# A change to a kernel

A Trainium2 kernel in raw Bass. Each change is traced through the code before it is run; then its result is given, and at the end why.

## The inputs

From the reference program:

~~~python
D_MODEL = 1024
BATCH = 1
SEQ = 256
DEPTH = 1
GRID_W = 64
CTX_LEN = 256
N_MIXERS = 2
MIXER_NA = 0
MIXER_CONV = 1
N_HEADS = 16
HEAD_DIM = D_MODEL // N_HEADS
WIN_ROWS = 8
WIN_COLS = 16
CONV_WIDTH = 31
N_EXPERTS = 32
TOP_K = 4
D_EXPERT = D_MODEL
SWIGLU_LIMIT = 7.0
SWIGLU_ALPHA = 1.702
EXPERT_BLOCK = 256
NORM_EPS = 1e-6
kernel_name = "hybrid_natten_conformer_moe_diffusion_block"
_drawn_inputs = setup_inputs
def setup_inputs(seed: int = 0) -> dict:
    key = jax.random.key(seed)
    ks = jax.random.split(key, 24)
    d, e, f = D_MODEL, N_EXPERTS, D_EXPERT
    n_na = len(range(MIXER_NA, DEPTH, N_MIXERS))
    n_conv = len(range(MIXER_CONV, DEPTH, N_MIXERS))
    nrm = lambda k, shp, s: jax.random.normal(k, shp, jnp.float32) * s
    return {
        'x': nrm(ks[0], (BATCH, SEQ, d), 1.0),
        'c': nrm(ks[1], (BATCH, d), 1.0),
        'ctx': nrm(ks[2], (BATCH, CTX_LEN, d), 1.0),
        'c_ctx': nrm(ks[3], (d,), 1.0),
        'w_ada': nrm(ks[4], (DEPTH, d, 6 * d), 0.5 * d ** -0.5),
        'b_ada': nrm(ks[5], (DEPTH, 6 * d), 0.01),
        'norm_g': 1.0 + nrm(ks[6], (DEPTH, 4, d), 0.1),
        'w_qkv': nrm(ks[7], (n_na, d, 3 * d), d ** -0.5),
        'w_o': nrm(ks[8], (n_na, d, d), d ** -0.5),
        'rpb': nrm(ks[9], (n_na, N_HEADS, 2 * WIN_ROWS - 1, 2 * WIN_COLS - 1), 0.1),
        'w_pw1': nrm(ks[10], (n_conv, d, 2 * d), d ** -0.5),
        'b_pw1': nrm(ks[11], (n_conv, 2 * d), 0.01),
        'w_dw': nrm(ks[12], (n_conv, CONV_WIDTH, d), CONV_WIDTH ** -0.5),
        'b_dw': nrm(ks[13], (n_conv, d), 0.01),
        'cn_g': 1.0 + nrm(ks[14], (n_conv, d), 0.1),
        'cn_b': nrm(ks[15], (n_conv, d), 0.01),
        'w_pw2': nrm(ks[16], (n_conv, d, d), d ** -0.5),
        'b_pw2': nrm(ks[17], (n_conv, d), 0.01),
        'w_router': nrm(ks[18], (DEPTH, d, e), d ** -0.5),
        'b_router': nrm(ks[19], (DEPTH, e), 0.01),
        'w_gu': nrm(ks[20], (DEPTH, e, d, 2 * f), d ** -0.5),
        'b_gu': nrm(ks[21], (DEPTH, e, 2 * f), 0.01),
        'w_down': nrm(ks[22], (DEPTH, e, f, d), f ** -0.5),
        'b_down': nrm(ks[23], (DEPTH, e, d), 0.01),
    }
def setup_inputs(seed=0):
    import zlib
    import numpy as np
    out = dict(_drawn_inputs(seed))
    spreads = {}
    factors = {'rpb': 3.64, 'b_router': 2.826, 'b_gu': 8.0, 'b_down': 8.0}
    for name, (base, spread) in spreads.items():
        noise = np.random.default_rng([zlib.crc32(name.encode()), seed]).standard_normal(out[name].shape)
        drawn = base * np.exp(spread * noise) if base else spread * noise
        out[name] = __import__('jax').numpy.asarray(drawn.astype(out[name].dtype))
    for name, factor in factors.items():
        out[name] = (out[name] * factor).astype(out[name].dtype)
    return out
~~~

## The kernel

This version passes the check below. Parts that the changes do not touch are left out, as marked.

~~~python
from contextlib import ExitStack
import concourse.bass as bass
from concourse import mybir
F32 = mybir.dt.float32
BF16 = mybir.dt.bfloat16
I32 = mybir.dt.int32
U32 = mybir.dt.uint32
ALU = mybir.AluOpType
ACT = mybir.ActivationFunctionType
AX = mybir.AxisListType
P = 128
D = 1024
KC = D // P
SEQ = 256
CTX = 256
TT = SEQ // P
TA = (SEQ + CTX) // P
KEYS = SEQ + CTX
HEADS = 16
HD = D // HEADS
GRID_W = 64
WIN_ROWS, WIN_COLS = 8, 16
RPB_R, RPB_C = 2 * WIN_ROWS - 1, 2 * WIN_COLS - 1
ROWS = SEQ // GRID_W
BROWS = ROWS + 2
E = 32
TOPK = 4
EPS = 1e-6
LIMIT = 7.0
ALPHA = 1.702
MASKED = -1e30
SLOTS = 64
BANK = 512
GU = 2 * D
UC = D // P
RING = 4
def build(nc, x, c_cols, ctx, w_ada, b_ada_cols, b_ada, norm_cols, norm_g, w_qkv, w_o, rpb,
          w_router, b_router, w_gu, b_gu, w_down, b_down, out):
    with ExitStack() as stack:
        def sb(name, shape, dt=F32):
            return stack.enter_context(nc.sbuf_tensor(name, shape, dt))
        def sem(name):
            return stack.enter_context(nc.semaphore(name))
        psum = stack.enter_context(nc.psum_tensor("psum", [P, 8, BANK], F32))
        warena = sb("warena", [P, 3 * KC * D])
        gu_slot = [warena[:, k * GU:(k + 1) * GU] for k in range(KC)]
        dn0 = KC * GU
        down_slot = [warena[:, dn0 + f * D:dn0 + (f + 1) * D] for f in range(KC)]
        ada_slot = gu_slot
        q_words = KC * BANK
        qkv_at = [dn0, dn0 + q_words] + [b * q_words for b in range(4)]
        qkv_blk = [warena[:, a:a + q_words].rearrange("p (k n) -> p k n", k=KC) for a in qkv_at]
        bias0 = 3 * KC * D - HEADS * BROWS * GRID_W
        bias = warena[:, bias0:].rearrange("p (h r w) -> p h r w", h=HEADS, r=BROWS)
        bada_rows = warena[:, bias0 - D:bias0]
        wo_sb = warena[:, 0:KC * D].rearrange("p (k n) -> p k n", k=KC)
        parena = sb("parena", [P, 14 * D])
        hT = parena[:, 0:4 * D].rearrange("p (k n) -> p k n", k=KC)
        xn = parena[:, 4 * D:8 * D].rearrange("p (t n) -> p t n", t=TA)
        kT = parena[:, 4 * D:8 * D].rearrange("p (k n) -> p k n", k=KC)
        v_sb = parena[:, 8 * D:12 * D].rearrange("p (t n) -> p t n", t=TA)
        qT = parena[:, 12 * D:14 * D].rearrange("p (k n) -> p k n", k=KC)
        oT = parena[:, 2 * D:4 * D].rearrange("p (k n) -> p k n", k=KC)
        acc = parena[:, 4 * D:6 * D].rearrange("p (t n) -> p t n", t=TT)
        h2T = parena[:, 6 * D:8 * D].rearrange("p (k n) -> p k n", k=KC)
        square = parena[:, 8 * D:9 * D]
        scaled = parena[:, 9 * D:11 * D].rearrange("p (t n) -> p t n", t=TT)
        bd_sb = parena[0:E, 11 * D:12 * D]
        eq, geq = (parena[:, 12 * D + i * 256:12 * D + (i + 1) * 256]
                   .rearrange("p (t k e) -> p t k e", t=TT, k=TOPK) for i in range(2))
        x_sb = sb("x_sb", [P, TT, D])
        h2 = sb("h2", [P, TT, D])
        ctx_sb = h2
        ring2 = h2[:].rearrange("p t n -> p (t n)")
        g2_row = sb("g2_row", [P, D])
        work = sb("work", [P, 6 * D])
        g1_row, sh2_row, a2_row = (work[:, i * D:(i + 1) * D] for i in range(3))
        ada_acc = work[:, 3 * D:4 * D]
        ada_rows = work[:, 3 * D:3 * D + BANK]
        ring = [ring2[:, 0:D], ring2[:, D:2 * D], work[:, 4 * D:5 * D], work[:, 5 * D:6 * D]]
        probs = [work[:, (3 + i) * D:(4 + i) * D].rearrange("p (t n) -> p t n", t=TT) for i in range(2)]
        probsT = [a.rearrange("p (k n) -> p k n", k=TA) for a in (work[:, 5 * D:6 * D], parena[:, 0:D])]
        xg_sb, gate_sb, up_sb, sig_sb, hid_sb, y_sb = (work[:, i * BANK:(i + 1) * BANK] for i in range(6))
        xgT, hidT = (work[:, i * BANK:(i + 1) * BANK].rearrange("p (c h s) -> p c h s", c=KC // 2, h=2)
                     for i in (6, 7))
        sel = work[:, 8 * BANK:8 * BANK + TT * SLOTS].rearrange("p (t s) -> p t s", t=TT)
        sel_gate = work[:, 9 * BANK:9 * BANK + TT * 2 * SLOTS].rearrange("p (t c s) -> p t c s", t=TT, c=2)
        selT = work[:, 10 * BANK:10 * BANK + SEQ]
        bgu_raw = ring2[0:3 * E, :]
        bgu3 = sb("bgu3", [3 * E, GU], BF16)
        expert_no = sb("expert_no", [3 * E, 1])
        pick = sb("pick", [3 * E, SLOTS], BF16)
# ... lines 93 to 96 left out
        before = sb("before", [P, P])
        ones = sb("ones", [P, P])
        slot_no = sb("slot_no", [P, SEQ])
        c_sb = sb("c_sb", [P, KC, 2])
        csig = sb("csig", [P, KC, 2])
# ... lines 102 to 104 left out
        ada = sb("ada", [P, 2 * KC, 2])
        a1 = sb("a1", [P, KC, 2])
        ss = sb("ss", [P, 12])
        var = sb("var", [P, 12])
        std = sb("std", [P, 12])
        rstd = sb("rstd", [P, 12])
        negmax = sb("negmax", [P, HEADS, TT])
        psumexp = sb("psumexp", [P, HEADS, TT])
        rsum = sb("rsum", [P, HEADS, TT])
        logits = parena[:, 13 * D + SEQ:13 * D + SEQ + TT * E].rearrange("p (t e) -> p t e", t=TT)
        top8 = sb("top8", [P, TT, 8])
        idx8 = sb("idx8", [P, TT, 8], U32)
        idxf = sb("idxf", [P, TT, 8])
        ntop = sb("ntop", [P, TT])
        e4 = sb("e4", [P, TT, TOPK])
        e4s = sb("e4s", [P, TT])
        e4r = sb("e4r", [P, TT])
        g4 = sb("g4", [P, TT, TOPK])
        member = parena[:, 13 * D + 2 * SEQ:13 * D + 2 * SEQ + TT * E].rearrange("p (t e) -> p t e", t=TT)
        gates = sb("gates", [P, TT, E])
        gatesT = parena[0:E, 13 * D:13 * D + SEQ]
        pos = sb("pos", [P, TT, E])
        nblk = sb("nblk", [1, E])
        one_row = sb("one_row", [1, E])
        cum = sb("cum", [1, E + 1])
        first_block = sb("first_block", [1, E + 1], I32)
        x_in, ctx_in, consts_in, tables_in, rows_in, bias_in, wo_in, out_done = (
            sem(n) for n in ("x_in", "ctx_in", "consts_in", "tables_in", "rows_in", "bias_in", "wo_in", "out_done"))
        ada_in = [sem(f"ada_in{k}") for k in range(KC)]
        qkv_in = [sem(f"qkv_in{b}") for b in range(6)]
        ring_in = [sem(f"ring_in{r}") for r in range(RING)]
        bada_in, bdown_in = sem("bada_in"), sem("bdown_in")
        const_ready, bias_masked = sem("const_ready"), sem("bias_masked")
        csig_ready, silu_ready = sem("csig_ready"), sem("silu_ready")
        squares, vars_ready, std_ready, rstd_ready, xn_ready = (
            sem(n) for n in ("squares", "vars_ready", "std_ready", "rstd_ready", "xn_ready"))
        ada_used, ada_ready, a1_ready = sem("ada_used"), sem("ada_ready"), sem("a1_ready")
        xT_ps, hT_dve, hT_act = sem("xT_ps"), sem("hT_dve"), sem("hT_act")
        proj_ps, proj_sb = sem("proj_ps"), sem("proj_sb")
        ada_step, ada_sum_ps, rows_ready = sem("ada_step"), sem("ada_sum_ps"), sem("rows_ready")
        scores_ps, negmax_ready, probs_ready = sem("scores_ps"), sem("negmax_ready"), sem("probs_ready")
        probsT_ps, probsT_sb, pv_ps, rsum_ready = (
            sem(n) for n in ("probsT_ps", "probsT_sb", "pv_ps", "rsum_ready"))
        oT_ready, attn_out_ps, norm_ready = sem("oT_ready"), sem("attn_out_ps"), sem("norm_ready")
        bgu_in, bgu_step, adaT_ps, ada_rows_ps, ada_rows_sb = (
            sem(n) for n in ("bgu_in", "bgu_step", "adaT_ps", "ada_rows_ps", "ada_rows_sb"))
        res_step, x1_ready, h2_ready = sem("res_step"), sem("x1_ready"), sem("h2_ready")
        h2T_ps, h2T_dve, h2T_act, logits_ps = sem("h2T_ps"), sem("h2T_dve"), sem("h2T_act"), sem("logits_ps")
        route_step = sem("route_step")
        route, top_exp, member_ready, gates_ready, pos_ps = (
            sem(n) for n in ("route", "top_exp", "member_ready", "gates_ready", "pos_ps"))
        gatesT_ps, gatesT_sb, bdown_ps, blocks_ready = (
            sem(n) for n in ("gatesT_ps", "gatesT_sb", "bdown_ps", "blocks_ready"))
        gu_in = [sem(f"gu_in{k}") for k in range(KC)]
        down_in = [sem(f"down_in{k}") for k in range(KC // 2)]
        slots_used, sel_ready, selT_ps, selT_sb = (
            sem(n) for n in ("slots_used", "sel_ready", "selT_ps", "selT_sb"))
        xg_ps, xg_sb_ready, gu_ps, swiglu, sig_ready = (
            sem(n) for n in ("xg_ps", "xg_sb_ready", "gu_ps", "swiglu", "sig_ready"))
        xgT_ps, xgT_sb, hidT_ps, hidT_sb = (sem(n) for n in ("xgT_ps", "xgT_sb", "hidT_ps", "hidT_sb"))
        y_ps, y_ready, comb_ps, comb_taken = (
            sem(n) for n in ("y_ps", "y_ready", "comb_ps", "comb_taken"))
        fin_step, fin_ready = sem("fin_step"), sem("fin_ready")
        block = stack.enter_context(nc.Block())
        N_CONST = 12
        USES = KC + KC // 2
        COUNTED = USES - 2
        XG, TURN, GATE, UP, YB, COMB, SELB = 0, 1, 2, 3, 4, 5, 7
        def expert_slot_dma(sp, s, e):
            if s < KC:
                src = w_gu[bass.ds(e, 1), s * P:(s + 1) * P, :].rearrange("o p n -> (o p) n")
                sp.dma_start(gu_slot[s], src).then_inc(gu_in[s], 16)
            else:
                f = s - KC
                src = w_down[bass.ds(e, 1), 2 * f * P:2 * (f + 1) * P, :].rearrange("o (c p) n -> (o p) c n", c=2)
                dst = warena[:, dn0 + 2 * f * D:dn0 + 2 * (f + 1) * D].rearrange("p (c n) -> p c n", c=2)
                sp.dma_start(dst, src).then_inc(down_in[f], 16)
        @block.sync
        def _(sp):
            sp.dma_start(c_sb[:], c_cols).then_inc(consts_in, 16)
            sp.dma_start(bac[:], b_ada_cols).then_inc(consts_in, 16)
            sp.dma_start(ng0[:], norm_cols).then_inc(consts_in, 16)
            sp.dma_start(x_sb[:], x[0].rearrange("(t p) n -> p t n", p=P)).then_inc(x_in, 16)
            sp.dma_start(ctx_sb[:], ctx[0].rearrange("(t p) n -> p t n", p=P)).then_inc(ctx_in, 16)
            for k in range(KC):
                sp.dma_start(ada_slot[k], w_ada[0, k * P:(k + 1) * P, 0:2 * D]).then_inc(ada_in[k], 16)
            wq = w_qkv[0].rearrange("(k p) n -> p k n", p=P)
            for b in range(6):
                if b >= 2:
                    sp.wait_ge(ada_used, 2 * (b - 1))
                sp.dma_start(qkv_blk[b], wq[:, :, b * BANK:(b + 1) * BANK]).then_inc(qkv_in[b], 16)
            sp.wait_ge(proj_ps, 8)
            for i in range(4):
                sp.dma_start(bada_rows[32 * i:32 * i + 1, :], b_ada[0:1, (2 + i) * D:(3 + i) * D]).then_inc(bada_in, 16)
            for a in range(2):
                for r in range(BROWS):
                    row = WIN_ROWS - 1 - 2 - a + r
                    src = bass.AP(tensor=rpb.tensor, offset=row * RPB_C + WIN_COLS - 1 - (GRID_W - 1),
                                  ap=[[1, GRID_W], [RPB_R * RPB_C, HEADS], [1, GRID_W]])
                    sp.dma_start(bias[GRID_W * a:GRID_W * (a + 1), :, r, :], src).then_inc(bias_in, 16)
            sp.dma_start(wr_sb[:], w_router[0].rearrange("(k p) e -> p k e", p=P)).then_inc(tables_in, 16)
            sp.dma_start(br_sb[:], b_router.to_broadcast([P, E])).then_inc(tables_in, 16)
            sp.wait_ge(proj_ps, 16)
            sp.dma_start(wo_sb, w_o[0].rearrange("(k p) n -> p k n", p=P)).then_inc(wo_in, 16)
            sp.wait_ge(proj_ps, 24)
            for s in range(4, KC):
                expert_slot_dma(sp, s, 0)
            sp.wait_ge(rows_ready, 4)
            for part in range(3):
                sp.dma_start(bgu_raw[part * E:(part + 1) * E, :], b_gu).then_inc(bgu_in, 16)
            sp.wait_ge(scores_ps, HEADS)
            for s in range(KC, USES):
                expert_slot_dma(sp, s, 0)
            sp.wait_ge(attn_out_ps, TT)
            sp.dma_start(bd_sb, b_down[0]).then_inc(bdown_in, 16)
            for s in range(4):
                expert_slot_dma(sp, s, 0)
            sp.wait_ge(blocks_ready, 1)
            with sp.Fori(1, E) as e:
                done = sp.value_load(first_block[0:1, bass.ds(e, 1)], min_val=1, max_val=4 * E)
                for s in range(USES):
                    if s == KC - 1:
                        sp.wait_ge(gu_ps, 2 * done)
                    elif s == USES - 1:
                        sp.wait_ge(y_ps, done)
                    else:
                        sp.wait_ge(slots_used, COUNTED * done + (s + 1 if s < KC else s))
                    expert_slot_dma(sp, s, e)
            for t in range(TT):
                sp.wait_ge(fin_ready, t + 1)
                sp.dma_start(out[0, t * P:(t + 1) * P, :], h2[:, t, :]).then_inc(out_done, 16)
            sp.wait_ge(out_done, 16 * TT)
        @block.gpsimd
        def _(pool):
            made = 0
            def make(ins):
                nonlocal made
                made += 1
                ins.then_inc(const_ready, 1)
                pool.wait_ge(const_ready, made)
# ... lines 245 to 263 left out
            for i in range(4 * KC):
# ... lines 265 to 267 left out
                if i >= RING:
                    last = i - RING
                    pool.wait_ge(ada_step, (KC + 1) * (last // KC) + last % KC + 1)
                pool.dma_start(ring[i % RING], w_ada[0, k * P:(k + 1) * P, (2 + cb) * D:(3 + cb) * D]) \
                    .then_inc(ring_in[i % RING], 16)
# ... lines 273 to 288 left out
            split = 0
            def part_of(ins):
                nonlocal split
                split += 1
                ins.then_inc(bgu_step, 1)
                pool.wait_ge(bgu_step, split)
# ... lines 295 to 302 left out
        def _(pe):
# ... lines 304 to 316 left out
            for k in range(KC):
                if k >= 4:
                    pe.wait_ge(hT_dve if k % 2 == 0 else hT_act, k // 2 - 1)
                for t in range(TA):
                    mm = pe.transpose(psum[:, k % 4, t * P:(t + 1) * P], xn[:, t, k * P:(k + 1) * P], ident[:])
                mm.then_inc(xT_ps, 1)
            def ada_sum(cb):
                pe.wait_ge(ada_step, (KC + 1) * (cb + 1))
                if cb >= 1:
                    pe.wait_ge(rows_ready, cb)
                for h in range(2):
                    mm = pe.matmul(psum[:, 6 + h, :], ones[:], ada_acc[:, h * BANK:(h + 1) * BANK],
                                   start=True, stop=True)
                mm.then_inc(ada_sum_ps, 1)
            pe.wait_ge(hT_dve, KC // 2)
            pe.wait_ge(hT_act, KC // 2)
            for n in range(24):
# ... lines 334 to 351 left out
                if n in (13, 16, 19, 22):
                    ada_sum((13, 16, 19, 22).index(n))
            def scores(h):
                j, r = h // 2, HD * (h % 2)
                if h < 2:
# ... lines 357 to 367 left out
                mm.then_inc(scores_ps, 1)
            def turn_probs(h):
                pe.wait_ge(norm_ready, h + 1)
                if h >= 1:
                    pe.wait_ge(probsT_sb, h)
                for k in range(TA):
                    for t in range(TT):
                        o = (k % 2) * SEQ + t * P
                        mm = pe.transpose(psum[:, 4 + k // 2, o:o + P], probs[h % 2][:, t, k * P:(k + 1) * P], ident[:])
                mm.then_inc(probsT_ps, 1)
            def values(j):
                pe.wait_ge(probsT_sb, 2 * j + 2)
                if j < 2:
                    pe.wait_ge(rows_ready, 4)
                else:
                    pe.wait_ge(oT_ready, j - 1)
                for k in range(TA):
                    for o in range(2):
                        h = 2 * j + o
                        mm = pe.matmul(psum[o * HD:(o + 1) * HD, 6 + j % 2, 0:SEQ], v_sb[:, k, h * HD:(h + 1) * HD],
                                       probsT[o][:, k, :], start=(k == 0), stop=(k == TA - 1))
                mm.then_inc(pv_ps, 1)
# ... lines 390 to 405 left out
            for k in range(KC):
                if k >= 4:
                    pe.wait_ge(h2T_dve if k % 2 == 0 else h2T_act, k // 2 - 1)
                for t in range(TT):
                    mm = pe.transpose(psum[:, k % 4, t * P:(t + 1) * P], h2[:, t, k * P:(k + 1) * P], ident[:])
# ... lines 411 to 414 left out
            for t in range(TT):
                for k in range(KC):
                    mm = pe.matmul(psum[:, 4, t * E:(t + 1) * E], h2T[:, k, t * P:(t + 1) * P], wr_sb[:, k, :],
                                   start=(k == 0), stop=(k == KC - 1))
            mm.then_inc(logits_ps, 1)
            pe.wait_ge(member_ready, TT)
            pe.matmul(psum[:, 5, 0:E], before[:], member[:, 0, :], start=True, stop=True)
            pe.matmul(psum[:, 5, E:2 * E], ones[:], member[:, 0, :], start=True, stop=False)
            pe.matmul(psum[:, 5, E:2 * E], before[:], member[:, 1, :], start=False, stop=True)
            pe.matmul(psum[:, 5, 2 * E:3 * E], ones[:], member[:, 0, :], start=True, stop=False)
            pe.matmul(psum[:, 5, 2 * E:3 * E], ones[:], member[:, 1, :], start=False, stop=True).then_inc(pos_ps, 1)
            pe.wait_ge(gates_ready, TT)
            for t in range(TT):
# ... lines 428 to 431 left out
            for t in range(TT):
                for h in range(2):
                    mm = pe.matmul(psum[:, 2 * t + h, :], gatesT[:, t * P:(t + 1) * P],
                                   bd_sb[:, h * BANK:(h + 1) * BANK], start=True, stop=True)
            mm.then_inc(bdown_ps, 1)
            def combine(g, n):
                t, h = n // 2, n % 2
                if n == 0:
                    pe.wait_ge(y_ready, g + 1)
                    pe.wait_ge(selT_sb, g + 1)
                pe.wait_ge(comb_taken, 4 * g + n + 3)
                half = slice(h * SLOTS, (h + 1) * SLOTS)
                pe.matmul(psum[:, COMB + h, :], selT[half, t * P:(t + 1) * P], y_sb[half, :],
                          start=True, stop=True).then_inc(comb_ps, 1)
            pe.wait_ge(blocks_ready, 1)
            pe.wait_ge(bgu_step, 6)
            pe.wait_ge(comb_taken, 4)
            with pe.Fori(0, E) as e:
                g_first = pe.value_load(first_block[0:1, bass.ds(e, 1)], min_val=0, max_val=4 * E)
                g_end = pe.value_load(first_block[0:1, bass.ds(e + 1, 1)], min_val=1, max_val=4 * E)
                with pe.Fori(g_first, g_end) as g:
                    pe.wait_ge(sel_ready, g + 1)
                    pe.wait_ge(selT_sb, g + 1)
                    for t in range(TT):
                        mm = pe.transpose(psum[:, SELB, t * P:(t + 1) * P],
                                          sel_gate[:, t].rearrange("p c s -> p (c s)"), ident[:])
                    mm.then_inc(selT_ps, 1)
                    for t in range(TT):
                        for h in range(2):
                            mm = pe.matmul(psum[h * SLOTS:(h + 1) * SLOTS, XG, :], sel[:, t, :],
                                           h2[:, t, h * BANK:(h + 1) * BANK], start=(t == 0), stop=(t == TT - 1))
                    mm.then_inc(xg_ps, 1)
                    combine(g, 0)
# ... lines 465 to 467 left out
                    mm.then_inc(xgT_ps, 1)
                    combine(g, 1)
                    for b in range(2):
                        for h in range(2):
                            c0 = b * D + h * BANK
                            pe.matmul(psum[h * SLOTS:(h + 1) * SLOTS, GATE + b, :], pick[:], bgu3[:, c0:c0 + BANK],
                                      start=True, stop=False)
                    pe.wait_ge(xgT_sb, g + 1)
                    for k in range(KC):
                        pe.wait_ge(gu_in[k], 16 * e + 16)
                        for b in range(2):
                            for h in range(2):
                                c0 = b * D + h * BANK
                                mm = pe.matmul(psum[h * SLOTS:(h + 1) * SLOTS, GATE + b, :], xgT[:, k % 4, k // 4, :],
                                               gu_slot[k][:, c0:c0 + BANK], start=False, stop=(k == KC - 1))
                            if k == KC - 1:
                                mm.then_inc(gu_ps, 1)
                        if k < KC - 1:
                            mm.then_inc(slots_used, 1)
                    combine(g, 2)
                    combine(g, 3)
                    pe.wait_ge(swiglu, 4 * g + 4)
                    for c in range(KC // 2):
                        mm = pe.transpose(psum[:, TURN, c * P:(c + 1) * P], hid_sb[:, c * P:(c + 1) * P], ident[:])
                    mm.then_inc(hidT_ps, 1)
                    pe.wait_ge(hidT_sb, g + 1)
                    for f in range(KC):
                        if f % 2 == 0:
                            pe.wait_ge(down_in[f // 2], 16 * e + 16)
                        for h in range(2):
                            mm = pe.matmul(psum[h * SLOTS:(h + 1) * SLOTS, YB, :], hidT[:, f % 4, f // 4, :],
                                           down_slot[f][:, h * BANK:(h + 1) * BANK],
                                           start=(f == 0), stop=(f == KC - 1))
                        if f == KC - 1:
                            mm.then_inc(y_ps, 1)
                        elif f % 2 == 1:
                            mm.then_inc(slots_used, 1)
            total = pe.value_load(first_block[0:1, E:E + 1], min_val=1, max_val=4 * E)
            for n in range(4):
                combine(total, n)
        @block.scalar
        def _(act):
            act.wait_ge(consts_in, 48)
            act.activation(csig[:], c_sb[:], ACT.Sigmoid).then_inc(csig_ready, 1)
            for t in range(TA):
                if t == 0:
                    act.wait_ge(x_in, 16)
                if t == TT:
                    act.wait_ge(ctx_in, 16)
                src = x_sb[:, t, :] if t < TT else ctx_sb[:, t - TT, :]
                if t > 0:
                    act.wait_ge(squares, t)
                act.activation(square, src, ACT.Square, accum_out=ss[:, t:t + 1]).then_inc(squares, 1)
            def deviation(n, lo, hi):
                act.wait_ge(vars_ready, n)
                act.activation(std[:, lo:hi], var[:, lo:hi], ACT.Sqrt).then_inc(std_ready, 1)
# ... lines 524 to 532 left out
            for n in range(24):
# ... lines 534 to 541 left out
                ins.then_inc(proj_sb, 1)
            def take_heads(j):
                act.wait_ge(pv_ps, j + 1)
                act.copy(oT[:, j, :], psum[:, 6 + j % 2, 0:SEQ]).then_inc(oT_ready, 1)
            for h in range(HEADS):
                act.wait_ge(negmax_ready, h + 1)
# ... lines 548 to 564 left out
            for t in range(TT):
                act.wait_ge(x1_ready, t + 1)
                act.wait_ge(squares, TA + 2 + t)
                act.activation(square, x_sb[:, t, :], ACT.Square, accum_out=ss[:, 6 + t:7 + t]).then_inc(squares, 1)
            deviation(3, 6, 8)
            for k in range(1, KC, 2):
                act.wait_ge(h2T_ps, k + 1)
                act.copy(h2T[:, k, :], psum[:, k % 4, 0:SEQ]).then_inc(h2T_act, 1)
            act.wait_ge(route, 1)
            for t in range(TT):
# ... lines 575 to 578 left out
            with act.Fori(0, E) as e:
                g_first = act.value_load(first_block[0:1, bass.ds(e, 1)], min_val=0, max_val=4 * E)
                g_end = act.value_load(first_block[0:1, bass.ds(e + 1, 1)], min_val=1, max_val=4 * E)
                with act.Fori(g_first, g_end) as g:
# ... lines 583 to 589 left out
                    act.copy(hidT, turned).then_inc(hidT_sb, 1)
                    act.wait_ge(y_ps, g + 1)
                    act.copy(y_sb, psum[:, YB, :]).then_inc(y_ready, 1)
            for t in range(TT):
                act.wait_ge(fin_step, t + 1)
                act.wait_ge(squares, TA + 4 + t)
                act.activation(square, acc[:, t, :], ACT.Square, accum_out=ss[:, 8 + t:9 + t]).then_inc(squares, 1)
            deviation(4, 8, 10)
        @block.vector
        def _(dve):
            def inverse_deviation(n, n_squares, lo, hi):
                dve.wait_ge(squares, n_squares)
                dve.tensor_scalar(var[:, lo:hi], ss[:, lo:hi], 1.0 / D, EPS, ALU.mult, ALU.add).then_inc(vars_ready, 1)
                dve.wait_ge(std_ready, n)
                dve.reciprocal(rstd[:, lo:hi], std[:, lo:hi]).then_inc(rstd_ready, 1)
                dve.wait_ge(rstd_ready, n)
# ... lines 606 to 610 left out
            for t in range(TA):
                src = x_sb[:, t, :] if t < TT else ctx_sb[:, t - TT, :]
                dve.tensor_scalar(xn[:, t, :], src, rstd[:, t:t + 1], None, ALU.mult).then_inc(xn_ready, 1)
            dve.wait_ge(ada_used, KC)
            dve.tensor_copy(ada_rows, psum[:, 4, :]).then_inc(ada_rows_sb, 1)
# ... lines 616 to 689 left out
            for t in range(TT):
# ... lines 691 to 693 left out
                dve.wait_ge(res_step, t + 1)
                dve.tensor_tensor(x_sb[:, t, :], scaled[:, t, :], x_sb[:, t, :], ALU.add).then_inc(x1_ready, 1)
            inverse_deviation(3, TA + 4, 6, 8)
            dve.wait_ge(bgu_step, 6)
            for t in range(TT):
# ... lines 699 to 701 left out
                dve.wait_ge(res_step, TT + t + 1)
                dve.tensor_tensor(h2[:, t, :], scaled[:, t, :], sh2_row, ALU.add).then_inc(h2_ready, 1)
            for k in range(0, KC, 2):
                dve.wait_ge(h2T_ps, k + 1)
                dve.tensor_copy(h2T[:, k, :], psum[:, k % 4, 0:SEQ]).then_inc(h2T_dve, 1)
            steps = [1]
            def routed(ins):
                steps[0] += 1
                ins.then_inc(route_step, 1)
                dve.wait_ge(route_step, steps[0] - 1)
            dve.wait_ge(logits_ps, 1)
            dve.wait_ge(tables_in, 32)
            routed(dve.tensor_tensor(logits, psum[:, 4, 0:TT * E].rearrange("p (t e) -> p t e", t=TT),
# ... lines 715 to 735 left out
            routed(dve.scalar_tensor_tensor(out=pos[:], in0=psum[:, 5, 0:TT * E].rearrange("p (t e) -> p t e", t=TT),
                                            scalar=1.0, in1=member, op0=ALU.add, op1=ALU.mult))
            routed(dve.tensor_scalar(pos[:], pos[:], -1.0, None, ALU.add))
            counts = psum[0:1, 5, 2 * E:3 * E]
            routed(dve.tensor_scalar(nblk[:], counts, float(SLOTS), 1.0, ALU.is_gt, ALU.add))
            for more in range(2, SEQ // SLOTS):
                routed(dve.scalar_tensor_tensor(out=nblk[:], in0=counts, scalar=float(more * SLOTS), in1=nblk[:],
                                                op0=ALU.is_gt, op1=ALU.add))
            routed(dve.memset(one_row[:], 1.0))
            routed(dve.memset(cum[:, 0:1], 0.0))
            routed(dve.tensor_tensor_scan(cum[:, 1:E + 1], one_row[:], nblk[:], 0.0, ALU.mult, ALU.add))
            routed(dve.tensor_copy(first_block[:], cum[:]))
            dve.wait_ge(gatesT_ps, 1)
            dve.tensor_copy(gatesT, psum[0:E, 6, 0:SEQ]).then_inc(gatesT_sb, 1)
            dve.memset(y_sb, 0.0).then_inc(y_ready, 1)
            dve.memset(selT, 0.0).then_inc(selT_sb, 1)
            dve.memset(one_row[:], 1.0).then_inc(slots_used, COUNTED)
            dve.wait_ge(bdown_ps, 1)
            for t in range(TT):
                for h in range(2):
                    dve.tensor_copy(acc[:, t, h * BANK:(h + 1) * BANK], psum[:, 2 * t + h, :]).then_inc(comb_taken, 1)
            dve.wait_ge(comb_taken, 4)
            dve.wait_ge(selT_sb, 1)
            dve.wait_ge(y_ready, 1)
            dve.wait_ge(route_step, steps[0] - 1)
            dve.memset(one_row[:], 1.0).then_inc(blocks_ready, 1)
            def add_rows(g, part):
                for n in part:
                    t, h = n // 2, n % 2
                    a = acc[:, t, h * BANK:(h + 1) * BANK]
                    dve.wait_ge(comb_ps, 4 * g + n + 1)
                    dve.wait_ge(comb_taken, 4 * g + n + 1)
                    dve.tensor_tensor(a, psum[:, COMB + h, :], a, ALU.add).then_inc(comb_taken, 1)
            with dve.Fori(0, E) as e:
                g_first = dve.value_load(first_block[0:1, bass.ds(e, 1)], min_val=0, max_val=4 * E)
                g_end = dve.value_load(first_block[0:1, bass.ds(e + 1, 1)], min_val=1, max_val=4 * E)
                with dve.Fori(g_first, g_end) as g:
# ... lines 773 to 780 left out
                    dve.tensor_scalar(pick[:], expert_no[:].to_broadcast([3 * E, SLOTS]),
                                      slot_no[0:3 * E, bass.ds(e, 1)], None, ALU.is_equal).then_inc(sel_ready, 1)
                    add_rows(g, (0, 1))
                    dve.wait_ge(gu_ps, 2 * g + 1)
                    dve.tensor_scalar(gate_sb, psum[:, GATE, :], LIMIT, None, ALU.min).then_inc(swiglu, 1)
                    dve.wait_ge(gu_ps, 2 * g + 2)
                    dve.tensor_scalar(up_sb, psum[:, UP, :], LIMIT, -LIMIT, ALU.min, ALU.max).then_inc(swiglu, 1)
                    dve.wait_ge(sig_ready, g + 1)
# ... lines 789 to 792 left out
                    add_rows(g, (2, 3))
                    dve.wait_ge(selT_ps, g + 1)
                    dve.tensor_copy(selT, psum[:, SELB, 0:SEQ]).then_inc(selT_sb, 1)
            total = dve.value_load(first_block[0:1, E:E + 1], min_val=1, max_val=4 * E)
            add_rows(total, range(4))
# ... lines 798 to 801 left out
            for t in range(TT):
                dve.scalar_tensor_tensor(out=acc[:, t, :], in0=acc[:, t, :], scalar=rstd[:, 8 + t:9 + t],
                                         in1=g2_row[:], op0=ALU.mult, op1=ALU.mult).then_inc(fin_step, 1)
                dve.wait_ge(fin_step, TT + t + 1)
                dve.tensor_tensor(h2[:, t, :], acc[:, t, :], x_sb[:, t, :], ALU.add).then_inc(fin_ready, 1)
def kernel(**inputs):
    import numpy as np
    import concourse.bacc as bacc
    from concourse.bass_utils import run_bass_kernel_spmd as run
    a = {n: np.asarray(v) for n, v in inputs.items()}
    def cols(v):
        return np.ascontiguousarray(np.moveaxis(v.reshape(v.shape[:-1] + (-1, P)), -1, 0))
    host = {
# ... lines 815 to 834 left out
    for name, v in host.items():
        arrays[f"in_{name}"] = np.ascontiguousarray(v)
        args.append(nc.dram_tensor(f"in_{name}", v.shape, F32, kind="ExternalInput").ap())
    out = nc.dram_tensor("out_0", (1, SEQ, D), F32, kind="ExternalOutput").ap()
# ... lines 839 to 842 left out
~~~

## The check

Each version is built for the chip and then run in the instruction-level simulator with its race detector on. The run must end, and the outputs must be finite and agree with the reference within bounds. A version can fail by a data race, a semaphore race, a deadlock, NaN or inf, wrong values, a read of memory that it has not written, or a refusal by the build. The simulator fills memory that was never written with NaN and refuses most reads of bytes that still belong to an earlier tile.

## Change 1, to the kernel above

~~~diff
--- before.py
+++ after.py
@@ -32,6 +32,8 @@
 SLOTS = 64
 BANK = 512
 GU = 2 * D
+UNIT = GU
+UNITS = 12
 UC = D // P
 RING = 4
 def build(nc, x, c_cols, ctx, w_ada, b_ada_cols, b_ada, norm_cols, norm_g, w_qkv, w_o, rpb,
@@ -42,11 +44,9 @@
         def sem(name):
             return stack.enter_context(nc.semaphore(name))
         psum = stack.enter_context(nc.psum_tensor("psum", [P, 8, BANK], F32))
-        warena = sb("warena", [P, 3 * KC * D])
-        gu_slot = [warena[:, k * GU:(k + 1) * GU] for k in range(KC)]
-        dn0 = KC * GU
-        down_slot = [warena[:, dn0 + f * D:dn0 + (f + 1) * D] for f in range(KC)]
-        ada_slot = gu_slot
+        warena = sb("warena", [P, 2 * 6 * UNIT])
+        dn0 = KC * UNIT
+        ada_slot = [warena[:, k * UNIT:(k + 1) * UNIT] for k in range(KC)]
         q_words = KC * BANK
         qkv_at = [dn0, dn0 + q_words] + [b * q_words for b in range(4)]
         qkv_blk = [warena[:, a:a + q_words].rearrange("p (k n) -> p k n", k=KC) for a in qkv_at]
@@ -61,12 +61,10 @@
         v_sb = parena[:, 8 * D:12 * D].rearrange("p (t n) -> p t n", t=TA)
         qT = parena[:, 12 * D:14 * D].rearrange("p (k n) -> p k n", k=KC)
         oT = parena[:, 2 * D:4 * D].rearrange("p (k n) -> p k n", k=KC)
-        acc = parena[:, 4 * D:6 * D].rearrange("p (t n) -> p t n", t=TT)
-        h2T = parena[:, 6 * D:8 * D].rearrange("p (k n) -> p k n", k=KC)
-        square = parena[:, 8 * D:9 * D]
-        scaled = parena[:, 9 * D:11 * D].rearrange("p (t n) -> p t n", t=TT)
-        bd_sb = parena[0:E, 11 * D:12 * D]
-        eq, geq = (parena[:, 12 * D + i * 256:12 * D + (i + 1) * 256]
+        acc = parena[:, 12 * D:14 * D].rearrange("p (t n) -> p t n", t=TT)
+        h2T = parena[:, 2 * D:4 * D].rearrange("p (k n) -> p k n", k=KC)
+        bd_sb = parena[0:E, 12 * D:13 * D]
+        eq, geq = (parena[:, 13 * D + i * 256:13 * D + (i + 1) * 256]
                    .rearrange("p (t k e) -> p t k e", t=TT, k=TOPK) for i in range(2))
         x_sb = sb("x_sb", [P, TT, D])
         h2 = sb("h2", [P, TT, D])
@@ -79,6 +77,8 @@
         ada_rows = work[:, 3 * D:3 * D + BANK]
         ring = [ring2[:, 0:D], ring2[:, D:2 * D], work[:, 4 * D:5 * D], work[:, 5 * D:6 * D]]
         probs = [work[:, (3 + i) * D:(4 + i) * D].rearrange("p (t n) -> p t n", t=TT) for i in range(2)]
+        square = work[:, 5 * D:6 * D]
+        scaled = work[:, 3 * D:5 * D].rearrange("p (t n) -> p t n", t=TT)
         probsT = [a.rearrange("p (k n) -> p k n", k=TA) for a in (work[:, 5 * D:6 * D], parena[:, 0:D])]
         xg_sb, gate_sb, up_sb, sig_sb, hid_sb, y_sb = (work[:, i * BANK:(i + 1) * BANK] for i in range(6))
         xgT, hidT = (work[:, i * BANK:(i + 1) * BANK].rearrange("p (c h s) -> p c h s", c=KC // 2, h=2)
@@ -111,7 +111,7 @@
         negmax = sb("negmax", [P, HEADS, TT])
         psumexp = sb("psumexp", [P, HEADS, TT])
         rsum = sb("rsum", [P, HEADS, TT])
-        logits = parena[:, 13 * D + SEQ:13 * D + SEQ + TT * E].rearrange("p (t e) -> p t e", t=TT)
+        logits = parena[:, 13 * D + 768:13 * D + 768 + TT * E].rearrange("p (t e) -> p t e", t=TT)
         top8 = sb("top8", [P, TT, 8])
         idx8 = sb("idx8", [P, TT, 8], U32)
         idxf = sb("idxf", [P, TT, 8])
@@ -120,9 +120,9 @@
         e4s = sb("e4s", [P, TT])
         e4r = sb("e4r", [P, TT])
         g4 = sb("g4", [P, TT, TOPK])
-        member = parena[:, 13 * D + 2 * SEQ:13 * D + 2 * SEQ + TT * E].rearrange("p (t e) -> p t e", t=TT)
+        member = parena[:, 13 * D + 896:13 * D + 896 + TT * E].rearrange("p (t e) -> p t e", t=TT)
         gates = sb("gates", [P, TT, E])
-        gatesT = parena[0:E, 13 * D:13 * D + SEQ]
+        gatesT = parena[0:E, 13 * D + 512:13 * D + 512 + SEQ]
         pos = sb("pos", [P, TT, E])
         nblk = sb("nblk", [1, E])
         one_row = sb("one_row", [1, E])
@@ -155,10 +155,9 @@
             sem(n) for n in ("route", "top_exp", "member_ready", "gates_ready", "pos_ps"))
         gatesT_ps, gatesT_sb, bdown_ps, blocks_ready = (
             sem(n) for n in ("gatesT_ps", "gatesT_sb", "bdown_ps", "blocks_ready"))
-        gu_in = [sem(f"gu_in{k}") for k in range(KC)]
-        down_in = [sem(f"down_in{k}") for k in range(KC // 2)]
-        slots_used, sel_ready, selT_ps, selT_sb = (
-            sem(n) for n in ("slots_used", "sel_ready", "selT_ps", "selT_sb"))
+        unit_in = [sem(f"unit_in{u}") for u in range(UNITS)]
+        units_used, sel_ready, selT_ps, selT_sb = (
+            sem(n) for n in ("units_used", "sel_ready", "selT_ps", "selT_sb"))
         xg_ps, xg_sb_ready, gu_ps, swiglu, sig_ready = (
             sem(n) for n in ("xg_ps", "xg_sb_ready", "gu_ps", "swiglu", "sig_ready"))
         xgT_ps, xgT_sb, hidT_ps, hidT_sb = (sem(n) for n in ("xgT_ps", "xgT_sb", "hidT_ps", "hidT_sb"))
@@ -167,18 +166,30 @@
         fin_step, fin_ready = sem("fin_step"), sem("fin_ready")
         block = stack.enter_context(nc.Block())
         N_CONST = 12
-        USES = KC + KC // 2
-        COUNTED = USES - 2
+        COUNTED = UNITS - 2
         XG, TURN, GATE, UP, YB, COMB, SELB = 0, 1, 2, 3, 4, 5, 7
-        def expert_slot_dma(sp, s, e):
-            if s < KC:
-                src = w_gu[bass.ds(e, 1), s * P:(s + 1) * P, :].rearrange("o p n -> (o p) n")
-                sp.dma_start(gu_slot[s], src).then_inc(gu_in[s], 16)
+        def unit_at(third, u):
+            third, n = (third + u // 6) % 3, u % 6
+            arena = parena if third == 2 else warena
+            base = 0 if third == 2 else third * 6 * UNIT
+            return arena[:, base + n * UNIT:base + (n + 1) * UNIT]
+        def load_unit(sp, e, third, u):
+            ex = bass.ds(e, 1)
+            if u < KC:
+                src = w_gu[ex, u * P:(u + 1) * P, :].rearrange("o p n -> (o p) n")
+                dst = unit_at(third, u)
             else:
-                f = s - KC
-                src = w_down[bass.ds(e, 1), 2 * f * P:2 * (f + 1) * P, :].rearrange("o (c p) n -> (o p) c n", c=2)
-                dst = warena[:, dn0 + 2 * f * D:dn0 + 2 * (f + 1) * D].rearrange("p (c n) -> p c n", c=2)
-                sp.dma_start(dst, src).then_inc(down_in[f], 16)
+                f = 2 * (u - KC)
+                src = w_down[ex, f * P:(f + 2) * P, :].rearrange("o (c p) n -> (o p) c n", c=2)
+                dst = unit_at(third, u).rearrange("p (c n) -> p c n", c=2)
+            sp.dma_start(dst, src).then_inc(unit_in[u], 16)
+        def wait_unit_used(sp, u, blocks):
+            if u == KC - 1:
+                sp.wait_ge(gu_ps, 2 * blocks)
+            elif u == UNITS - 1:
+                sp.wait_ge(y_ps, blocks)
+            else:
+                sp.wait_ge(units_used, COUNTED * blocks + (u + 1 if u < KC else u))
         @block.sync
         def _(sp):
             sp.dma_start(c_sb[:], c_cols).then_inc(consts_in, 16)
@@ -207,29 +218,36 @@
             sp.wait_ge(proj_ps, 16)
             sp.dma_start(wo_sb, w_o[0].rearrange("(k p) n -> p k n", p=P)).then_inc(wo_in, 16)
             sp.wait_ge(proj_ps, 24)
-            for s in range(4, KC):
-                expert_slot_dma(sp, s, 0)
+            for u in range(4, KC):
+                load_unit(sp, 0, 0, u)
             sp.wait_ge(rows_ready, 4)
             for part in range(3):
                 sp.dma_start(bgu_raw[part * E:(part + 1) * E, :], b_gu).then_inc(bgu_in, 16)
             sp.wait_ge(scores_ps, HEADS)
-            for s in range(KC, USES):
-                expert_slot_dma(sp, s, 0)
+            for u in range(KC, UNITS):
+                load_unit(sp, 0, 0, u)
             sp.wait_ge(attn_out_ps, TT)
             sp.dma_start(bd_sb, b_down[0]).then_inc(bdown_in, 16)
-            for s in range(4):
-                expert_slot_dma(sp, s, 0)
+            for u in range(4):
+                load_unit(sp, 0, 0, u)
+            for u in (0, 2, 3, 4, 5, 1):
+                if u == 1:
+                    sp.wait_ge(logits_ps, 1)
+                load_unit(sp, 1, 2, u)
+            def load_expert(e, third, units):
+                before_last = sp.value_load(first_block[0:1, bass.ds(e - 1, 1)], min_val=0, max_val=4 * E)
+                last = sp.value_load(first_block[0:1, bass.ds(e, 1)], min_val=1, max_val=4 * E)
+                for u in units:
+                    if u < 6:
+                        wait_unit_used(sp, u + 6, before_last)
+                    else:
+                        wait_unit_used(sp, u - 6, last)
+                    load_unit(sp, e, third, u)
             sp.wait_ge(blocks_ready, 1)
-            with sp.Fori(1, E) as e:
-                done = sp.value_load(first_block[0:1, bass.ds(e, 1)], min_val=1, max_val=4 * E)
-                for s in range(USES):
-                    if s == KC - 1:
-                        sp.wait_ge(gu_ps, 2 * done)
-                    elif s == USES - 1:
-                        sp.wait_ge(y_ps, done)
-                    else:
-                        sp.wait_ge(slots_used, COUNTED * done + (s + 1 if s < KC else s))
-                    expert_slot_dma(sp, s, e)
+            load_expert(1, 2, range(6, UNITS))
+            with sp.Fori(0, (E - 2) // 3) as i:
+                for r in range(3):
+                    load_expert(sp.snap(3 * i + 2 + r), 2 * (2 + r) % 3, range(UNITS))
             for t in range(TT):
                 sp.wait_ge(fin_ready, t + 1)
                 sp.dma_start(out[0, t * P:(t + 1) * P, :], h2[:, t, :]).then_inc(out_done, 16)
@@ -446,7 +464,8 @@
             pe.wait_ge(blocks_ready, 1)
             pe.wait_ge(bgu_step, 6)
             pe.wait_ge(comb_taken, 4)
-            with pe.Fori(0, E) as e:
+            def expert(e, third):
+                unit = [unit_at(third, u) for u in range(UNITS)]
                 g_first = pe.value_load(first_block[0:1, bass.ds(e, 1)], min_val=0, max_val=4 * E)
                 g_end = pe.value_load(first_block[0:1, bass.ds(e + 1, 1)], min_val=1, max_val=4 * E)
                 with pe.Fori(g_first, g_end) as g:
@@ -474,16 +493,16 @@
                                       start=True, stop=False)
                     pe.wait_ge(xgT_sb, g + 1)
                     for k in range(KC):
-                        pe.wait_ge(gu_in[k], 16 * e + 16)
+                        pe.wait_ge(unit_in[k], 16 * e + 16)
                         for b in range(2):
                             for h in range(2):
                                 c0 = b * D + h * BANK
                                 mm = pe.matmul(psum[h * SLOTS:(h + 1) * SLOTS, GATE + b, :], xgT[:, k % 4, k // 4, :],
-                                               gu_slot[k][:, c0:c0 + BANK], start=False, stop=(k == KC - 1))
+                                               unit[k][:, c0:c0 + BANK], start=False, stop=(k == KC - 1))
                             if k == KC - 1:
                                 mm.then_inc(gu_ps, 1)
                         if k < KC - 1:
-                            mm.then_inc(slots_used, 1)
+                            mm.then_inc(units_used, 1)
                     combine(g, 2)
                     combine(g, 3)
                     pe.wait_ge(swiglu, 4 * g + 4)
@@ -493,15 +512,20 @@
                     pe.wait_ge(hidT_sb, g + 1)
                     for f in range(KC):
                         if f % 2 == 0:
-                            pe.wait_ge(down_in[f // 2], 16 * e + 16)
+                            pe.wait_ge(unit_in[KC + f // 2], 16 * e + 16)
                         for h in range(2):
                             mm = pe.matmul(psum[h * SLOTS:(h + 1) * SLOTS, YB, :], hidT[:, f % 4, f // 4, :],
-                                           down_slot[f][:, h * BANK:(h + 1) * BANK],
+                                           unit[KC + f // 2][:, (f % 2) * D + h * BANK:(f % 2) * D + (h + 1) * BANK],
                                            start=(f == 0), stop=(f == KC - 1))
                         if f == KC - 1:
                             mm.then_inc(y_ps, 1)
                         elif f % 2 == 1:
-                            mm.then_inc(slots_used, 1)
+                            mm.then_inc(units_used, 1)
+            with pe.Fori(0, E // 3) as i:
+                for r in range(3):
+                    expert(pe.snap(3 * i + r), 2 * r % 3)
+            for e in range(E - E % 3, E):
+                expert(e, 2 * e % 3)
             total = pe.value_load(first_block[0:1, E:E + 1], min_val=1, max_val=4 * E)
             for n in range(4):
                 combine(total, n)
@@ -749,7 +773,7 @@
             dve.tensor_copy(gatesT, psum[0:E, 6, 0:SEQ]).then_inc(gatesT_sb, 1)
             dve.memset(y_sb, 0.0).then_inc(y_ready, 1)
             dve.memset(selT, 0.0).then_inc(selT_sb, 1)
-            dve.memset(one_row[:], 1.0).then_inc(slots_used, COUNTED)
+            dve.memset(one_row[:], 1.0).then_inc(units_used, COUNTED)
             dve.wait_ge(bdown_ps, 1)
             for t in range(TT):
                 for h in range(2):
~~~

### Trace

1. The diff, hunk by hunk.
   - `UNIT` = 2048 words and `UNITS` = 12 are added.
   - `warena` becomes `2 * 6 * UNIT`; `gu_slot` and `down_slot` go.
   - `acc` moves to `parena` 12D:14D, `h2T` to 2D:4D, `bd_sb` to 12D:13D, `eq`/`geq` to 13D:13D+512.
   - `square` moves to `work[5D:6D]`, `scaled` to `work[3D:5D]`.
   - `logits`, `member`, `gatesT` move to 13D+768, +896, +512.
   - `gu_in[8]` and `down_in[4]` become `unit_in[12]`; `slots_used` is renamed `units_used`.
   - `unit_at`, `load_unit`, `wait_unit_used` replace `expert_slot_dma`.
   - The sync queue loads expert 1's units 0..5 early, then runs `load_expert`.
   - The tensor queue gets `expert(e, third)` in a loop over 10 triples plus experts 30 and 31.

2. Sizes. `warena` was 3·8·1024 = 24576 words and is now 2·6·2048 = 24576, so `bias0` and the qkv addresses hold. `dn0` = 8·2048 = 16384 as before. A third is 6·2048 = 12288 words = 12D, so third 2 is `parena` 0:12D, and 12D:14D is left for `acc`. No growth in space.

3. Do the thirds rotate consistently? The tensor queue uses `2 * r % 3`: expert 0 starts at third 0, expert 1 at 2, expert 2 at 1, expert 3 at 0. Each spans its own third and the next. The sync queue's `2 * (2 + r) % 3` gives 1, 0, 2 for experts 2, 3, 4, which agrees. The last triple, i = 9, is 29, 30, 31. On the tensor queue, 30 gets 60 % 3 = 0 and 31 gets 62 % 3 = 2; the sync queue gives 0 and 2 to r = 1 and 2. All match.

4. Are overwrites guarded? Units 0..5 of expert e replace units 6..11 of expert e−2, and units 6..11 replace 0..5 of e−1. `before_last` is `first_block[e-1]`, the blocks through e−2; `last` counts through e−1. `units_used` starts at 10 by `then_inc(units_used, COUNTED)` and rises 10 per block: 7 for k = 0..6, 3 for f = 1, 3, 5. Unit u < 7 of the last of B blocks ends at 10 + 10(B−1) + u + 1 = 10B + u + 1, and unit 8 at 10B + 8. The formula gives those. Unit 7 uses `gu_ps` 2B and unit 11 uses `y_ps` B. The slot bytes are protected.

5. Early third-2 loads. After `sp.wait_ge(attn_out_ps, TT)` units 0, 2, 3, 4, 5 land on 0:2D and 4D:12D (`hT`, `probsT[1]`, `kT`, `v_sb`), whose tensor reads precede the attention output. The Trainium skill's tensor engine page says matmuls complete in program order. Unit 1 covers 2D:4D, where `h2T` now lives, and `sp.wait_ge(logits_ps, 1)` follows the last `h2T` read. Closed.

6. `acc` over `bd_sb`, `gatesT`, `member`, `eq`. The first `acc` write follows `dve.wait_ge(bdown_ps, 1)`, after the reads of `gatesT` and `bd_sb`. `member`'s tensor reads ended at `pos_ps`. `bd_sb` over `qT`: its load follows the attention output, hence every score. `h2T` over `oT`: the copies wait on `h2T_ps`, issued after the output matmuls.

7. `square` and `scaled` in `work`. `scaled` covers both `probs`, last read by the transposes before the attention output. It also covers `xgT`, `hidT`, `sel`, `sel_gate`, first used in the expert loop. `square` covers `probsT[0]` and `selT`; the final squares follow `fin_step`, after the last combine. The early squares also cover `ring[3]`, which the gpsimd queue fills at i = 3. Lines 265-267 would show whether that fill follows the squares; they are left out. The first ring slots alias `ctx_sb`, which is read until `xn_ready`, so an ordering there is needed by the old code too, but nothing printed settles it.

8. Can the arrival semaphore tell one expert's unit from the next? Each `unit_in[u]` is shared by all 32 experts, while physical storage now differs between consecutive experts. Formerly the reload of `gu_slot[k]` waited until the matmul consuming it had finished, and that matmul had itself passed `gu_in[k]`; hence only one load per semaphore was in flight.
   The new code issues `for u in range(4): load_unit(sp, 0, 0, u)` and at once `for u in (0, 2, 3, 4, 5, 1): ... load_unit(sp, 1, 2, u)`. For u = 0 there is no wait between expert 0's load into `warena[:, 0:2048]` and expert 1's load into `parena[:, 0:2048]`. Both do `.then_inc(unit_in[0], 16)`.

9. The consumer is `pe.wait_ge(unit_in[0], 16 * e + 16)`, that is ≥ 16 for e = 0. Two loads can contribute 32 in total, and 16 can be made of some +1s from each. The Trainium skill's DMA page says the up to 16 DMA engines finish independently, and that with two DMAs in flight on one semaphore such a wait can pass before the earlier has fully landed. Does the single sync queue order them? That page denies FIFO completion per issuing engine. Does a later wait help? `logits_ps` guards only u = 1, and it orders nothing about expert 0's unit 1 load. So for u = 0..5 no wait separates the first two loads.

10. Steady state. Expert 3's unit 0 waits for expert 1's unit 6 to be used (`units_used` ≥ 10·first_block[2] + 7). Expert 2's unit 0 was issued earlier and need not have been waited for by the tensor queue, which is still in expert 1. So `unit_in[0]` again has two outstanding loads while the wait for 48 is pending. The same holds for units 6..11: expert 2's unit 6 waits only for expert 1's unit 0, not for expert 1's unit 6 to have arrived. The pattern recurs at every expert.

11. Deadlock? Expert e's loads wait only on experts e−1 and e−2, whose units were issued before. Expert 1's unit 1 waits `logits_ps`, which needs none of these loads. No cycle.

12. Build. Matmul operands keep 512 columns and the same partitions; `unit[KC + f // 2]` at `(f % 2) * D` picks the same rows of `w_down` as before. `snap` of `3 * i + r` is an affine expression; nothing printed shows a refusal.

13. Weighing: addresses, rotation and reuse counts hold. The fault met first is the shared arrival semaphore: the wait for 16 on `unit_in[0]` can be met by increments of two unordered loads. The pair is issued back to back on every run, so a detector that checks semaphore ordering should report it. Stale weights or a data race would be its consequence. The residual doubts are the unseen ring wait and whether the detector treats same-queue loads as ordered.

Verdict before the run: it fails with a semaphore race (chance of passing: 22 in 100).

### Result

The version failed with a semaphore race.

~~~text
SemaphoreRace: PE (I-1491) waits for semaphore $180 unit_in0 >= 16, which can be met by SP (I-112) (incremented it to 16) and also by SP (I-116) (incremented it to 32): on hardware the wait may pass after either.
~~~

## Trying a fix

Steps 8 to 10 found it: I-112 and I-116 are the loads of unit 0 for experts 0 and 1, both incrementing `unit_in0`, on which I-1491 awaits 16. Each of the 18 storage units needs its own arrival semaphore, because reuse there is already gated.

~~~diff
--- before.py
+++ after.py
@@ -156,5 +156,5 @@
         gatesT_ps, gatesT_sb, bdown_ps, blocks_ready = (
             sem(n) for n in ("gatesT_ps", "gatesT_sb", "bdown_ps", "blocks_ready"))
-        unit_in = [sem(f"unit_in{u}") for u in range(UNITS)]
+        unit_in = [sem(f"unit_in{u}") for u in range(3 * 6)]
         units_used, sel_ready, selT_ps, selT_sb = (
             sem(n) for n in ("units_used", "sel_ready", "selT_ps", "selT_sb"))
@@ -174,4 +174,6 @@
             base = 0 if third == 2 else third * 6 * UNIT
             return arena[:, base + n * UNIT:base + (n + 1) * UNIT]
+        def arrival(third, u):
+            return unit_in[(third + u // 6) % 3 * 6 + u % 6]
         def load_unit(sp, e, third, u):
             ex = bass.ds(e, 1)
@@ -183,5 +185,5 @@
                 src = w_down[ex, f * P:(f + 2) * P, :].rearrange("o (c p) n -> (o p) c n", c=2)
                 dst = unit_at(third, u).rearrange("p (c n) -> p c n", c=2)
-            sp.dma_start(dst, src).then_inc(unit_in[u], 16)
+            sp.dma_start(dst, src).then_inc(arrival(third, u), 16)
         def wait_unit_used(sp, u, blocks):
             if u == KC - 1:
@@ -465,5 +467,6 @@
             pe.wait_ge(bgu_step, 6)
             pe.wait_ge(comb_taken, 4)
-            def expert(e, third):
+            def expert(e, i, r):
+                third = 2 * r % 3
                 unit = [unit_at(third, u) for u in range(UNITS)]
                 g_first = pe.value_load(first_block[0:1, bass.ds(e, 1)], min_val=0, max_val=4 * E)
@@ -494,5 +497,5 @@
                     pe.wait_ge(xgT_sb, g + 1)
                     for k in range(KC):
-                        pe.wait_ge(unit_in[k], 16 * e + 16)
+                        pe.wait_ge(arrival(third, k), 32 * i + 16 * ((r + k // 6) // 2) + 16)
                         for b in range(2):
                             for h in range(2):
@@ -513,5 +516,5 @@
                     for f in range(KC):
                         if f % 2 == 0:
-                            pe.wait_ge(unit_in[KC + f // 2], 16 * e + 16)
+                            pe.wait_ge(arrival(third, KC + f // 2), 32 * i + 16 * ((r + 1) // 2) + 16)
                         for h in range(2):
                             mm = pe.matmul(psum[h * SLOTS:(h + 1) * SLOTS, YB, :], hidT[:, f % 4, f // 4, :],
@@ -524,7 +527,7 @@
             with pe.Fori(0, E // 3) as i:
                 for r in range(3):
-                    expert(pe.snap(3 * i + r), 2 * r % 3)
+                    expert(pe.snap(3 * i + r), i, r)
             for e in range(E - E % 3, E):
-                expert(e, 2 * e % 3)
+                expert(e, e // 3, e % 3)
             total = pe.value_load(first_block[0:1, E:E + 1], min_val=1, max_val=4 * E)
             for n in range(4):
~~~

A storage unit is reloaded only after matmuls that passed its previous arrival wait, so one load per semaphore is in flight. Each unit is filled twice per three experts; the targets 32i + 16 and 32i + 32 follow that order for every r and half. Six more semaphores bring the list to 117, below the 256 on the core, of which some are reserved. The left-out ring wait before `square`'s new bytes are refilled remains the main risk, together with a fault hidden by the first message. Chance of passing: 80 in 100.

The patched version passed the check.

The pass confirms the 18 storage-unit semaphores and the targets 32i + 16 and 32i + 32 in the simulator; the patched version was not run on a chip. It cures the fault: each reload already waits for a matmul that passed that unit's previous arrival wait. No wait is added to the sync queue, so the early loads stay in flight together. The price is six semaphores. The printed code shows no other place to mend.

## Why change 1 failed

The deciding rule is on the Trainium skill's DMA page: DMA engines finish independently, so DMAs of one queue need not complete in order, and two in flight on one semaphore let a wait pass early. Before the change, a slot was reloaded only after a matmul that had itself passed the arrival wait. By that page a chip can read stale weights too; that was not run.

The trace in hindsight. Steps 8 and 9 decided it, and step 10 carried it to later experts; the message itself reports only the first pair. Step 10 is too wide for units 6 to 11: its pattern holds there only where the expert before has a single block. With more blocks, the reload waits for a matmul of that expert's last block, and the tensor queue has already passed the arrival waits of all its units in the first block. For units 0 to 5 the number of blocks does not matter. One wording in step 13 is false: "The pair is issued back to back". Three loads, units 1 to 3, stand between; only a separating wait is missing. Step 9's "no wait separates the first two loads" holds for units 0 to 5 only of waits for arrival: `logits_ps` stands between the loads of unit 1, and `rows_ready`, `scores_ps` and `attn_out_ps` between those of units 4 and 5, but none of them shows that the earlier load has landed. Step 7 left the `ring[3]` and `ctx_sb` ordering open on left-out lines; the patched version has the same placements and passed, so the simulator raised nothing there. The doubt whether same-queue loads count as ordered is settled by the message for these two loads on one semaphore: they do not. Step 12's build doubt is settled as well, since the version ran.

To carry over. When weight buffers are rotated so that the next load no longer waits for the previous one's consumer, check each arrival semaphore for two DMAs in flight: separate storage does not separate their increments, and issue on one queue does not order completion.
